# A change to a kernel

A Trainium2 kernel in Tile. Each change is traced through the code before it is run; then its result is given, and at the end why.

## The inputs

From the reference program:

~~~python
D_MODEL = 2048
BATCH = 1
SEQ = 256
DEPTH = 2
GRID_W = 64
CTX_LEN = 256
MIX_WIDTH = D_MODEL
RET_WIDTH = D_MODEL // 4
RET_HEAD_DIM = 128
RET_HEADS = RET_WIDTH // RET_HEAD_DIM
RET_CHUNK = 128
RET_GN_EPS = 1e-5
MLA_WIDTH = D_MODEL // 2
MLA_V = 128
MLA_HEADS = MLA_WIDTH // MLA_V
MLA_NOPE = 128
MLA_ROPE = 64
Q_LORA = D_MODEL // 4
KV_LORA = D_MODEL // 8
ATTN_BLOCK = 128
ROPE_BASE = 10000.0
MLA_SCALE = (MLA_NOPE + MLA_ROPE) ** -0.5
RWKV_WIDTH = D_MODEL // 4
RWKV_HEAD = 64
RWKV_HEADS = RWKV_WIDTH // RWKV_HEAD
RWKV_LORA = 64
RWKV_FEAT = 3 * RWKV_WIDTH + 4 * RWKV_LORA
RWKV_GN_EPS = 64e-5
IN_WIDTHS = (RET_WIDTH, RET_WIDTH, RET_WIDTH, RET_WIDTH,
             Q_LORA, KV_LORA, MLA_ROPE, MLA_WIDTH,
             RWKV_FEAT, RWKV_WIDTH)
N_IN = sum(IN_WIDTHS)
ALPHA = (2 * DEPTH) ** 0.25
OUT_INIT = (8 * DEPTH) ** -0.25
LN_EPS = 1e-5
RMS_EPS = 1e-6
F32 = jnp.float32
kernel_name = 'hybrid_ret_mla_rwkv7_diffusion_block'
~~~

The reference program's inputs, by name, type and shape:

~~~text
x: float32 [1, 256, 2048]
c: float32 [1, 2048]
ctx: float32 [1, 256, 2048]
c_ctx: float32 [2048]
w_ada: float32 [2, 2048, 6144]
b_ada: float32 [2, 6144]
w_in: float32 [2, 2048, 6208]
ret_decay_logit: float32 [2, 2, 4]
ret_gn_g: float32 [2, 512]
mla_q_norm_g: float32 [2, 512]
mla_w_uq: float32 [2, 512, 1536]
mla_kv_norm_g: float32 [2, 256]
mla_w_ukv: float32 [2, 256, 2048]
rwkv_shift_mu: float32 [2, 2, 1792]
rwkv_w0: float32 [2, 2, 512]
rwkv_w2: float32 [2, 2, 64, 512]
rwkv_a0: float32 [2, 2, 512]
rwkv_a2: float32 [2, 2, 64, 512]
rwkv_k_k: float32 [2, 512]
rwkv_k_a: float32 [2, 512]
rwkv_r_k: float32 [2, 8, 64]
rwkv_gn_g: float32 [2, 512]
w_out: float32 [2, 2048, 2048]
ln_g: float32 [2, 2048]
ln_b: float32 [2, 2048]
~~~

## The kernel

This version passes the check below. Parts that the changes do not touch are left out, as marked.

~~~python
import math
from contextlib import ExitStack
import numpy as np
import concourse.bass as bass
import concourse.tile as tile
from concourse import mybir
from concourse._compat import with_exitstack
F32 = mybir.dt.float32
BF16 = mybir.dt.bfloat16
F32R = mybir.dt.float32r
AF = mybir.ActivationFunctionType
ALU = mybir.AluOpType
AX = mybir.AxisListType
PSUM = bass.MemoryType.PSUM
DRAM = bass.MemoryType.DRAM
L = 2
D = 2048
KT = D // 128
T = 512
NCTX = 256
N_IN = 6208
ALPHA = (2 * L) ** 0.25
LN_EPS = 1e-5
RMS_EPS = 1e-6
RET_EPS = 1e-5
RW_EPS = 64e-5
MLA_SCALE = 192 ** -0.5
RET_SCALE = 128 ** -0.5
CDEC = math.exp(-0.5)
FILL = [
    dict(zq=0.7, end0=17.28, a0=3.38, a1=0.7, ada=2.41, begin=3.59, sq=2.6, nr=8.0, z0=5.0,
         gram=0.7, tp=0.4, inv0=0.7, inv1=14.0, inv2=15.0, pA=1.2, pB=1.2, xy=0.6, u=0.5, zp=0.5,
         kr=8.65, rss=3.69, rms=7.04, pj=1.74, rope=3.02, s0=5.05, s=0.47, av=1.41, s1=1.5, end=5.5, ret0=0.85,
         ret=2.09),
    dict(zq=0.2, end0=15.71, ada=6.79, begin=9.04, sq=1.32, nr=8.31, z0=5.0, gram=0.5, tp=0.3,
         inv0=0.7, inv1=14.0, inv2=17.0, pA=1.2, pB=1.2, xy=0.68, u=0.45, zp=0.55, kr=9.24, rss=1.71, rms=3.8,
         pj=0.14, rope=2.75, s0=3.42, s=0.0, av=0.0, s1=0.49, end=0.82, ret0=0.45, ret=1.57),
]
NRAW = 9
HPO = 300
RP = True
NHI = 4
SUBE = ((1,), (1,))
GRAN = 3
MOVE = 0
YE = 10
DUTY = 0.9
RES = 5
YA = 4
CUT = 1
APRE = 1
BEFORE = (12, 0)
ADQ = 0.3
NLATE = 3
NADA = 1
XR = 2
START = ((0, 2), (2, 4), (4, 8), (8, 12), (12, 16))
NLN = 0
NORM = (0, 1, 2)
NK = 2
NSTG = 3
LAG = 1
C_RQ, C_RK, C_RV, C_RG = 0, 512, 1024, 1536
C_CQ, C_CKV, C_KR, C_MG = 2048, 2560, 2816, 2880
C_FEAT, C_WG = 3904, 5696
CST = {}
# ... lines 67 to 71 left out
NCST = _off
def shape_constants():
    c = np.zeros((128, NCST), np.float32)
    def put(name, a):
        o, e = CST[name]
        c[: a.shape[0], o:o + a.shape[1]] = a
# ... lines 78 to 96 left out
    put("val", np.tile(np.array([[-CDEC / 2, CDEC / 2, RMS_EPS, -0.5, 0, 0, 0, 0]]), (128, 1)))
# ... lines 98 to 102 left out
PR = {}
# ... lines 104 to 108 left out
NPR = _off
KORDER = list(range(12, 16)) + list(range(4, 12)) + list(range(0, 4))
PRSRC = ("rwkv_w0", "rwkv_a0", "rwkv_k_k", "rwkv_k_a", "rwkv_r_k", "rwkv_gn_g", "mla_q_norm_g", "mla_kv_norm_g",
         "ret_gn_g", "ln_g", "ln_b", "b_ada")
def layouts(I):
    cols = [I["c"].reshape(KT, 128), I["c_ctx"].reshape(KT, 128)]
    for l in range(L):
        cols += [I["rwkv_shift_mu"][l].reshape(-1, 128)]
        cols += [I[n][l].reshape(-1, 128) for n in PRSRC]
    prm = np.ascontiguousarray(np.concatenate(cols, 0).T)
    xt = np.concatenate([I["ctx"][0], I["x"][0]], 0)
    xt = np.ascontiguousarray(xt.reshape(T, KT, 128).transpose(2, 1, 0))
    return prm, xt
@with_exitstack
def hybrid_kernel(ctx, tc, I, out, dbg=None, layers=L):
# ... lines 124 to 126 left out
    TT = nc.vector.tensor_tensor
    TS = nc.vector.tensor_scalar
    STT = nc.vector.scalar_tensor_tensor
    mm = nc.tensor.matmul
    def copy_a(o, i):
        act(out=o, in_=i, func=AF.Copy)
    manual = tc.manual_schedule(engines={mybir.EngineType.PE})
    manual.__enter__()
    cp = ctx.enter_context(tc.tile_pool(name="const", bufs=1))
    hp = ctx.enter_context(tc.tile_pool(name="hy", bufs=1))
    wp = ctx.enter_context(tc.tile_pool(name="w", bufs=3))
    stp = ctx.enter_context(tc.tile_pool(name="stg", bufs=NSTG))
    dr = ctx.enter_context(tc.tile_pool(name="scr", bufs=1, space=DRAM))
    pm = ctx.enter_context(tc.tile_pool(name="pmain", bufs=3, space=PSUM))
    psm = ctx.enter_context(tc.tile_pool(name="psm", bufs=4, space=PSUM))
    pa = ctx.enter_context(tc.tile_pool(name="pa", bufs=1, space=PSUM))
    def pbank(shape, name="sm"):
        return psm.tile(shape, F32, tag="sm", name=name)
    cst = cp.tile([128, CST["mkf"][0]], F32, name="cst")
    masks = cp.tile([128, 2, 128], BF16, name="masks")
    def K(name, n=128):
        o, e = CST[name]
        return cst[:n, o:e]
    idn = K("idn")
    def val(i):
        o, _ = CST["val"]
        return cst[:, o + i:o + i + 1]
    scv = cp.tile([128, KT + 15, 2], F32, name="scv")
    adaT = [cp.tile([128, 48, 2], F32, name=f"adaT{l}") for l in range(L)]
    prm = cp.tile([128, 2 * KT + L * NPR], F32, name="prm")
# ... lines 157 to 159 left out
    dpr = [cp.tile([128, 48], F32, name=f"dpr{l}") for l in range(L)]
    with tc.tile_pool(name="ini", bufs=1) as ip:
        m32 = ip.tile([128, 256], F32, name="m32")
# ... lines 163 to 165 left out
        cth = ip.tile([128, 2, KT], F32, name="cth")
        act(out=cth, in_=ct, func=AF.Tanh, scale=0.5)
        STT(out=cth, in0=cth, scalar=1.0, in1=ct, op0=ALU.add, op1=ALU.mult)
# ... lines 169 to 172 left out
            def pr(name):
                o, e = PR[name]
                return p[:, o:e]
# ... lines 176 to 184 left out
    def ret_decay(mp, l):
        lg = cp.tile([128, 8], F32, name=f"lg{l}")
        nc.sync.dma_start(out=lg, in_=I["ret_decay_logit"][l].rearrange("d h -> (d h)").unsqueeze(0)
                            .to_broadcast([128, 8]))
        e, q, z2, s = (mp.tile([128, 8], F32, tag=f"lg{i}", name=f"lg{i}", bufs=1) for i in range(4))
        TS(out=e, in0=lg, scalar1=-1.0, scalar2=None, op0=ALU.mult)
        TT(out=e, in0=e, in1=lg, op=ALU.min)
        act(out=e, in_=e, func=AF.Exp)
        TS(out=q, in0=e, scalar1=2.0, scalar2=None, op0=ALU.add)
        nc.vector.reciprocal(out=q, in_=q)
        TT(out=q, in0=q, in1=e, op=ALU.mult)
        TT(out=z2, in0=q, in1=q, op=ALU.mult)
        nc.vector.memset(s, 1.0 / 19)
        for n in (17, 15, 13, 11, 9, 7, 5, 3, 1):
            TT(out=s, in0=s, in1=z2, op=ALU.mult)
            TS(out=s, in0=s, scalar1=1.0 / n, scalar2=None, op0=ALU.add)
        TT(out=s, in0=s, in1=q, op=ALU.mult)
        TS(out=q, in0=lg, scalar1=0.0, scalar2=None, op0=ALU.min)
        STT(out=lg, in0=s, scalar=-2.0, in1=q, op0=ALU.mult, op1=ALU.add)
        return lg
    with tc.tile_pool(name="dec", bufs=1) as ip:
        decays = [ret_decay(ip, l) for l in range(layers)]
    def prc(l, name, i):
        o, _ = PR[name]
        return prT[l][:, o + i:o + i + 1]
    def dpc(l, i):
        return dpr[l][:, i:i + 1]
    def split(raw, pool, bufs, sub):
        hi = pool.tile([128, raw.shape[1], raw.shape[2]], F32R, tag="whi", name="whi", bufs=bufs)
        lo = pool.tile([128, raw.shape[1], raw.shape[2]], F32R, tag="wlo", name="wlo", bufs=bufs)
        act(out=hi, in_=raw, func=AF.Copy)
        sub.tensor_tensor(out=lo, in0=raw, in1=hi.bitcast(F32), op=ALU.subtract)
        return [(hi[:, q, :], lo[:, q, :]) for q in range(raw.shape[1])]
    def stream(src, kn, cn, pool):
        h = 512 // cn
        res = []
        for i in range(0, kn, h):
            raw = pool.tile([128, h, cn], F32, tag="raw", name="raw", bufs=2)
            o = 0
            for s, n in src:
                dma(out=raw[:, :, o:o + n], in_=s[:, i:i + h])
                o += n
            res += split(raw, pool, 2, nc.vector)
        return res
# ... lines 229 to 232 left out
    def piece(src, prep, use):
        pieces.append((src, prep, use))
    def ahead(i, store, which, n, make):
        c = 0
        for j in range(i, min(len(pieces), i + 40)):
            if (pieces[j][1] is not None) == which:
                if j not in store:
                    make(j)
                c += 1
                if c == n:
                    return
    def units():
        i = 0
        while True:
            def load(j, tag, bufs):
                src = pieces[j][0]
                loaded[j] = wp.tile([128, src.shape[1], src.shape[2]], F32, tag=tag, name=tag, bufs=bufs)
                dma(out=loaded[j], in_=src)
            def prepare(j):
                ready[j] = pieces[j][1](loaded[j])
# ... lines 253 to 264 left out
    def prepare_loaded(load, prepare):
        def f(j):
            if j not in loaded:
                load(j, "raw", NRAW - NHI + 1)
            prepare(j)
        return f
    mainline = units()
    looking = [False]
    def look():
        looking[0] = True
        next(mainline)
    def settle(us):
        for d in deferred:
            d[0] -= us
        while True:
            d = [d for d in deferred if d[0] <= 0]
            if not d:
                return
            deferred.remove(d[0])
            d[0][1]()
    def defer(what, fn, tag=None):
        deferred.append([FILL[now[0]][what] if isinstance(what, str) else what, fn, tag])
    def flush(tag=None):
        for d in deferred:
            if tag is None or d[2] == tag:
                d[0] = 0.0
        settle(0.0)
    def M(what):
        credit[0] += FILL[now[0]][what] if isinstance(what, str) else what
        while credit[0] > 0:
            t = next(mainline)
            if t == 0.0:
                settle(credit[0])
                credit[0] = 0.0
                return
            credit[0] -= t
            settle(t)
    def run_to(mark):
        n = marks[mark] if isinstance(mark, str) else mark
        limit[0] = max(limit[0], n)
        while pos[0] < n:
            settle(next(mainline))
    def allow(mark):
        limit[0] = max(limit[0], marks[mark])
    def mm3(ps, ah, al, bh, bl, first, last):
        mm(ps, lhsT=ah, rhs=bh, start=first, stop=False)
        mm(ps, lhsT=ah, rhs=bl, start=False, stop=False)
        mm(ps, lhsT=al, rhs=bh, start=False, stop=last)
    def split_act(dst_h, dst_l, src):
        act(out=dst_h, in_=src, func=AF.Copy)
        TT(out=dst_l, in0=src, in1=dst_h.bitcast(F32), op=ALU.subtract)
    def sc(k):
        return scv[:, k:k + 16, :].rearrange("p k a -> p (k a)")
    def ada_part(ps):
        part = stp.tile([128, 512], F32, tag="stg", name="apart")
        copy_a(part[:, :ps.shape[1]], ps)
        return part
    def ada_end(l, f0, ps, part, n=4, which=None):
        for q in which or range(n):
            nc.tensor.transpose(ps[:, 128 * q:128 * q + 128], part[:, 128 * q:128 * q + 128], idn)
        if which and which[-1] < n - 1:
            return
        o = PR["bada"][0] + f0
        s4 = stp.tile([128, 4, 2], F32, tag="s4", name="s4", bufs=1)
        nc.vector.tensor_reduce(out=s4[:, :n], in_=ps[:, :128 * n].rearrange("p (q g u) -> p q u g", g=4, u=32)[:, :, 0:2],
                                axis=AX.X, op=ALU.add)
        TT(out=adaT[l][:, f0:f0 + n, :], in0=s4[:, :n],
           in1=prT[l][:, o:o + n].unsqueeze(2).to_broadcast([128, n, 2]), op=ALU.add)
    def ada_first(l, f0, n, xp):
        cn = 128 * n
        ps = pa.tile([128, 512], F32, tag="pa", name="adap", bufs=1)
        wv = I["w_ada"][l].rearrange("(k p) c -> p k c", p=128)
        h = 2048 // cn
        for kc in range(0, KT, h):
            raw = xp.tile([128, h, cn], F32, tag="xraw", name="xraw", bufs=4)
# ... lines 340 to 351 left out
    def ada_pieces(l, b):
        wv = I["w_ada"][l].rearrange("(k p) c -> p k c", p=128)
        st = {}
        def use(raw, k):
            if k == 0:
                flush("ada")
                st["ps"] = pa.tile([128, 512], F32, tag="pa", name="adap", bufs=1)
            for g in range(4):
                mm(st["ps"][32 * g:32 * g + 32, :], lhsT=sc(k + g), rhs=raw[:, g], start=(k == 0),
                   stop=(k == KT - 4))
            if k == KT - 4:
                part = ada_part(st["ps"])
                for q in range(4):
                    defer(FILL[now[0]]["ada"] + ADQ * q, lambda q=q: ada_end(l, 4 * b, st["ps"], part, 4, (q,)), "ada")
            yield 0.9
        return [(wv[:, k:k + 4, b * 512:b * 512 + 512], None, lambda raw, k=k: use(raw, k)) for k in range(0, KT, 4)]
    def sub_engine(l):
        return lambda k: (nc.vector, nc.gpsimd)[SUBE[l][k % len(SUBE[l])]]
    scr = {}
    for n, k in (("g", 16), ("cq", 4), ("ckv", 2), ("kr", 1), ("rq", 4), ("rk", 4), ("rv", 4), ("yr", 4), ("ya", 8), ("yw", 4)):
        for l in range(layers):
            scr[n, l] = dr.tile([k, 128, T], F32, name=f"s_{n}{l}")
    x1s = dr.tile([2, 128, D], F32, name="x1s")
    gates = [dr.tile([KT, 2, 128], F32, name=f"gates{l}") for l in range(layers)]
    state = {}
    def group(l, pairs, steps, sub, held=0, part=False):
        wv = I["w_in"][l].rearrange("(k p) c -> p k c", p=128)
        ps, acc = {}, {}
        def use(st, p, k0, cn):
            o = 0
            for i, (w, lat, ev) in enumerate(pairs[p][1]):
# ... lines 383 to 385 left out
                if k0 == k1:
                    shape = [128, T - a]
                    ps[p, i] = pbank(shape, "pmx") if p < held else pm.tile(shape, F32, tag="pm", name="pm")
                for q, (hi, lo) in enumerate(st):
                    k = k0 + q
                    H = state["H", l][k]
# ... lines 392 to 398 left out
                if k == k2 - 1:
# ... lines 400 to 402 left out
                    elif k1 == 0:
                        acc[p, i] = state["part"].tile([128, T - a], F32, tag=f"ac{p}{i}", name="pacc", bufs=1)
# ... lines 405 to 420 left out
    def feat_specs(l, hf):
        last = l == L - 1
        specs = []
        for n in range(3):
            def ev(j, n=n):
                return lambda: ev_feat(l, 4 * n + 2 * hf + j, state["ft", l, hf][n][:, j])
            specs.append((C_FEAT + 512 * n + 256 * hf, [(128, last and n == 0, ev(j)) for j in range(2)]))
        return specs
    def spaced(x):
        return 4 * int(x) + int(4 * min(1.0, (x - int(x)) / DUTY))
    def plan():
        for l in range(layers):
# ... lines 433 to 437 left out
            def proj(name, *pairs):
                for p in pairs:
                    seq.extend((name, pc) for pc in group(l, [p], [(0, KT)], sub_engine(l)))
            def tiles(name, n, w=128, lat=False, sc_=1.0):
                return [[(w, lat, lambda i=i + q, l=l: ev_scr(name, l, i, scale=sc_, w=w)) for q in range(min(2, n))]
                        for i in range(0, n, 2)]
# ... lines 444 to 505 left out
    def new_H(k, name):
        return (hp.tile([128, T], F32R, tag=f"Hh{k}", name=name), hp.tile([128, T], F32R, tag=f"Hl{k}", name=name))
    def make_H(l, z, k, sca, sft):
        if isinstance(z, list):
            ps = pm.tile([128, T], F32, tag="pm", name="hT")
            for t in range(4):
                nc.tensor.transpose(ps[:, t * 128:(t + 1) * 128], z[t][:, k * 128:(k + 1) * 128], idn)
        else:
            ps = z
        H = new_H(k, "H")
        state.setdefault(("H", l), {})[k] = H
        hf = stp.tile([128, T], F32, tag="stg", name="hf")
        for g, sl in ((1, slice(0, NCTX)), (0, slice(NCTX, T))):
            TS(out=hf[:, sl], in0=ps[:, sl], scalar1=sca[:, k, g:g + 1], scalar2=sft[:, k, g:g + 1], op0=ALU.mult,
               op1=ALU.add)
        split_act(H[0], H[1], hf)
    def ev_scr(name, l, i, lat=False, scale=1.0, w=128):
        def f(ps):
            n = ps.shape[1]
            s = stp.tile([128, T], F32, tag="stg", name="stg")
            act(out=s[:w, :n], in_=ps, func=AF.Copy, scale=scale)
            nc.sync.dma_start(out=scr[name, l][i, :w, T - n:], in_=s[:w, :n])
        return f
    def ev_gate(l, i):
        def f(ps):
            n = ps.shape[1]
            t = stp.tile([128, T], F32, tag="stg", name="gth")
            s = stp.tile([128, T], F32, tag="stg", name="stg")
            act(out=t[:, :n], in_=ps, func=AF.Tanh, scale=0.5)
            STT(out=s[:, :n], in0=t[:, :n], scalar=1.0, in1=ps, op0=ALU.add, op1=ALU.mult)
            nc.sync.dma_start(out=scr["g", l][i, :, T - n:], in_=s[:, :n])
        return f
    def ev_feat(l, i, dst, tanh=False):
        def f(ps):
            n = ps.shape[1]
            psv = ps.rearrange("p (s t) -> p s t", t=NCTX)
            dv = dst[:, T - n:].rearrange("p (s t) -> p s t", t=NCTX)
            act(out=dv, in_=psv, func=AF.Copy, scale=dpc(l, i))
            e = NCTX - 1
            STT(out=dv[:, :, 1:], in0=psv[:, :, :e], scalar=prc(l, "mu0", i), in1=dv[:, :, 1:], op0=ALU.mult,
                op1=ALU.add)
            STT(out=dv[:, :, :e], in0=psv[:, :, 1:], scalar=prc(l, "mu1", i), in1=dv[:, :, :e], op0=ALU.mult,
                op1=ALU.add)
            if tanh:
                act(out=dst, in_=dst, func=AF.Tanh)
        return f
    def rwkv(rp, l, last):
        twl, al = state["lora", l]
        hs = lambda h: slice(64 * h, 64 * h + 64)
        v4 = lambda ap: ap.rearrange("p (c t) -> p c t", t=64)
        chain = lambda: tc.high_priority(offset=HPO)
        half, Z = {}, [None, None]
        def open_half(hf):
            run_to(f"lora{l}" if hf == 0 else f"fB{l}")
            kF = state["ft", l, hf][1]
            h = half[hf] = dict(kk=rp.tile([128, 2, T], F32, tag="kkF", name="kkF", bufs=1),
                                w2=rp.tile([128, 2, 256], F32, tag="w2t", name="w2t", bufs=1), sq=[])
            for q, src in ((0, "rwkv_w2"), (1, "rwkv_a2")):
                nc.sync.dma_start(out=h["w2"][:, q, :],
                                  in_=I[src][l].rearrange("d r c -> (d r) c")[:, 256 * hf:256 * hf + 256])
            for j in range(2):
                sq = rp.tile([128, T], F32, tag="tb", name="sq", bufs=6)
                act(out=sq, in_=kF[:, j], func=AF.Square, scale=prc(l, "kk", 2 * hf + j))
                h["sq"].append(sq)
        def key_norms(hf):
            h = half[hf]
            ss = pbank([128, 2, 4, 2], "ss")
            for j in range(2):
                for t in range(4):
                    mm(ss[:, j, t], lhsT=h["sq"][j][:, 128 * t:128 * t + 128], rhs=K("blk")[:, 0:128:64], start=True,
                       stop=True)
            h["rn"] = rp.tile([128, 2, 4, 2], F32, tag="rn", name="rn", bufs=1)
            TS(out=h["rn"], in0=ss, scalar1=2.0, scalar2=1e-24, op0=ALU.mult, op1=ALU.max)
            nc.gpsimd.tensor_tensor(out=h["rn"], in0=h["rn"], in1=val(3).to_broadcast([128, 16]), op=ALU.pow)
        def unit_keys(hf, j):
            kF, h = state["ft", l, hf][1], half[hf]
            nr = pbank([128, T], "nr")
            for t in range(4):
                for p in range(2):
                    mm(nr[64 * p:64 * p + 64, 128 * t:128 * t + 128],
                       lhsT=h["rn"][:, j, t, p:p + 1].to_broadcast([128, 64]), rhs=idn, start=True, stop=True)
            STT(out=h["kk"][:, j], in0=kF[:, j], scalar=prc(l, "kk", 2 * hf + j), in1=nr, op0=ALU.mult,
                op1=ALU.mult)
        class Segment:
            def __init__(self, n):
                self.n, (self.hf, self.seg) = n, divmod(n, 2)
                self.need = not (last and self.seg == 0)
                self.NY = 128 if self.need else 64
                self.s0 = self.seg * NCTX
                self.sg = slice(self.s0, self.s0 + NCTX)
                self.c0 = 2 * self.hf
                self.F = state["ft", l, self.hf]
                self.AR, self.pC, self.bf = {}, {}, {}
        def prepare(S, d, j):
            rF, kF, vF = S.F
            h = half[S.hf]
            if d not in S.AR:
                S.AR[d] = rp.tile([128, 2, 4, 128], F32, tag="AR", name="AR", bufs=3)
                S.pC[d] = rp.tile([128, 2, 4], F32, tag="pC", name="pC", bufs=4)
# ... lines 605 to 611 left out
            th = rp.tile([128, 2, NCTX], F32, tag="tb", name="th", bufs=6)
            act(out=fwd(th[:, 0]), in_=z[:, 0], func=AF.Tanh, scale=0.5, bias=dpc(l, 14 + 4 * d + c))
            act(out=fwd(th[:, 1]), in_=z[:, 1], func=AF.Tanh, scale=0.5, bias=dpc(l, 22 + 4 * d + c))
            w = rp.tile([128, 2, 4, 65], F32, tag="w", name="w", bufs=2)
# ... lines 616 to 627 left out
            PT = nc.gpsimd.tensor_tensor if RP else TT
# ... lines 629 to 634 left out
            bf = S.bf[d, j] = rp.tile([128, 4, 2, 64], F32, tag="tb", name="bf", bufs=6)
# ... lines 636 to 644 left out
        ORDER = [(d, j) for d in range(2) for j in range(2)]
        def grams(S, d, j):
            ar, bf, mk, NY = S.AR[d], S.bf[d, j], masks[:, d], S.NY
            gps = [pbank([128, 4, 128], "gram") for p in range(2)]
            for i in range(4):
                for p in range(2):
                    hsl = slice(64 * p, 64 * p + 64)
                    mm(gps[p][:, i, :NY], lhsT=bf[hsl, i].rearrange("p a t -> p (a t)"),
                       rhs=ar[hsl, j, i, :NY], start=True, stop=True)
            for p in range(2):
                with chain():
                    TT(out=S.G[:, d, :, 2 * j + p, :NY], in0=gps[p][:, :, :NY],
                       in1=mk[:, :NY].unsqueeze(1).to_broadcast([128, 4, NY]), op=ALU.mult)
        def token_major(S, d, j):
            bf = S.bf[d, j]
            tp = pbank([128, 4, 128], "bkT")
            for i in range(4):
                nc.tensor.transpose(tp[:, i], bf[:, i].rearrange("p a t -> p (a t)"), idn)
            act(out=S.BK[d][:, :, j, :], in_=tp, func=AF.Copy)
        def inverse_blocks(S):
            Gr = S.G.rearrange("p d i h c -> p (d i h) c")
            Mt = {}
            for n in (1, 0):
                m = rp.tile([128, 16, 32], F32, tag="tb", name="Mt", bufs=6)
                for b in range(2):
                    bs = slice(32 * b, 32 * b + 32)
                    with chain():
                        nc.vector.transpose(out=m[bs], in_=Gr[bs, :, 32 * b + 16 * n:32 * b + 16 * n + 16]
                                            .rearrange("p r t -> p t r"))
                        copy_a(m[64 + 32 * b:96 + 32 * b], m[bs])
                Mt[n] = m
            W32 = rp.tile([128, 16, 32], F32, tag="bs", name="S", bufs=1)
            with chain():
                nc.gpsimd.memset(W32, 0.0)
                for q in range(2):
                    nc.gpsimd.memset(W32[64 * q:64 * q + 64].rearrange("p a b -> p (a b)")[:, q:512:34], 1.0)
            with chain():
                for s in range(31, 0, -1):
                    r0 = s // 2
                    n = 16 - r0
                    tmp = rp.tile([128, 256], F32, tag="W", name="stmp", bufs=4)
                    h = (s // 2 if s > 1 else 0) if CUT else 0
                    parts = [(h, s), (0, h)] if h else [(0, s)]
                    tvs = [tmp[:, n * a:n * b].rearrange("p (a b) -> p a b", b=b - a) for a, b in parts]
                    for tv, (a, b) in zip(tvs, parts):
                        TT(out=tv, in0=W32[:, r0:, s:s + 1].to_broadcast([128, n, b - a]),
                           in1=Mt[s // 16][:, s % 16:s % 16 + 1, a:b].to_broadcast([128, n, b - a]), op=ALU.mult)
                    for tv, (a, b) in zip(tvs, parts):
                        TT(out=W32[:, r0:, a:b], in0=W32[:, r0:, a:b], in1=tv, op=ALU.add)
                for b in range(2):
                    bs = slice(32 * b, 32 * b + 32)
                    for q in range(2):
                        nc.vector.transpose(out=Gr[bs, :, bs].rearrange("p r t -> p t r")[:, q::2],
                                            in_=W32[64 * q + 32 * b:64 * q + 32 * b + 32])
        def inverse_rest(S):
            Gr = S.G.rearrange("p d i h c -> p (d i h) c")
            lo, hi = slice(0, 32), slice(32, 64)
            TA = [rp.tile([128, 16, 32], F32, tag="tb", name="TA", bufs=6) for d in range(2)]
# ... lines 703 to 705 left out
            def quadrants(name, product, target):
                ps = [pbank([128, 8, 32], name) for d in range(2)]
                qs = [slice(32 * c, 32 * c + 32) for c in range(4)]
                for k in range(8):
                    for c in range(4):
                        lhs, rhs = product(8 * c + k)
                        mm(ps[c // 2][qs[c], k], lhsT=lhs, rhs=rhs, start=True, stop=True)
                with chain():
                    for n in range(2):
                        copy_a(target(n), ps[0][qs[n]])
                        nc.vector.tensor_copy(out=target(2 + n), in_=ps[1][qs[2 + n]])
                M(name)
            quadrants("pA", lambda r: (Gr[lo, r, hi], TA[r // 16][lo, r % 16]),
                      lambda c: TA[c // 2][hi, 8 * (c % 2):8 * (c % 2) + 8])
            quadrants("pB", lambda r: (TA[r // 16][hi, r % 16], Gr[hi, r, hi]),
                      lambda c: Gr[lo, 8 * c:8 * c + 8, hi])
        def scan(S, hook):
            rF, kF, vF = S.F
            s0, need, AR, BK, pC = S.s0, S.need, S.AR, S.BK, S.pC
            G = [S.G[:, d] for d in range(2)]
            Y = S.Y = rp.tile([128, 4, 256], F32, tag="Y", name="Y", bufs=1)
            Zc = rp.tile([128, 2, 2, 128], F32, tag="bs", name="Zc", bufs=1)
            xyt = pbank([128, 2, 256], "xy")
            xy = [xyt[:, d] for d in range(2)]
            uz = [pbank([128, 512], "uz") for d in range(2)]
            W = [None, None]
            def values(d, i):
                flat = vF.rearrange("p j t -> p (j t)")
                for j in range(2):
                    a = T * j + s0 + 64 * (3 - i if d else i)
                    if a:
                        nc.tensor.transpose(uz[d][:, 128 * j:128 * j + 128], flat[:, a - 64:a + 64], idn)
                    else:
                        mm(uz[d][64:128, 128 * j:128 * j + 128], lhsT=flat[:, 0:64], rhs=idn, start=True, stop=True)
                W[d] = rp.tile([128, 256], F32, tag="W", name="W", bufs=4)
                with chain():
                    nc.vector.tensor_copy(out=W[d][64:128], in_=uz[d][64:128, 0:256])
            halves = (slice(0, 64), slice(64, 128)) if need else (slice(0, 64),)
            def from_values(d, i):
                for h in range(4):
                    for r in halves:
                        mm(xy[d][r, hs(h)], lhsT=G[d][64:128, i, h, r], rhs=W[d][64:128, hs(h)],
                           start=(h == 0 and d == 0), stop=(Z[d] is None and h == 3 and d == 1 and r.start == 0))
            def decayed(d, i):
                with chain():
                    nc.gpsimd.tensor_tensor(out=Zc[:, d], in0=Z[d],
                                            in1=pC[d][:, :, i:i + 1].to_broadcast([128, 2, 128]), op=ALU.mult)
# ... lines 753 to 757 left out
            M("zp")
            for d in range(2):
                from_values(d, 0)
            for i in range(4):
                for d in range(2):
                    if Z[d] is not None:
                        for j in range(2):
                            for r in halves:
                                mm(xy[d][r, 128 * j:128 * j + 128], lhsT=AR[d][:, j, i, r], rhs=Z[d][:, j, :],
                                   start=False, stop=(d == 1 and j == 1 and r.start == 0))
                with chain():
                    copy_a(Y[0:64, i % 2::2, :], xyt[0:64])
                hook(f"A{i}")
                M("xy")
                for d in range(2):
                    for h in range(4):
                        mm(uz[d][0:64, hs(h)], lhsT=G[d][0:64, i, h, 0:64], rhs=Y[0:64, 2 * d + i % 2, hs(h)],
                           start=True, stop=True)
                    with chain():
                        copy_a(W[d][0:64], uz[d][0:64, 0:256])
                M("u")
                if not (S.seg == 1 and i == 3):
                    for d in range(2):
                        zp = uz[d][:, 256:384].rearrange("p (j e) -> p j e", j=2)
                        for h in range(4):
                            j, p = divmod(h, 2)
                            mm(zp[hs(p), j], lhsT=BK[d][:, i, j, hs(p)], rhs=W[d][:, hs(h)], start=True, stop=True)
                        Zn = Zb[d][i % 2]
                        with chain():
                            for h in range(4):
                                j, p = divmod(h, 2)
                                if Z[d] is None:
                                    TS(out=Zn[hs(p), j, hs(p)], in0=zp[hs(p), j], scalar1=pC[d][hs(p), j, i:i + 1],
                                       scalar2=None, op0=ALU.mult)
                                else:
                                    STT(out=Zn[hs(p), j, hs(p)], in0=zp[hs(p), j], scalar=pC[d][hs(p), j, i:i + 1],
                                        in1=Zc[hs(p), d, j, hs(p)], op0=ALU.mult, op1=ALU.add)
                        Z[d] = Zn
                        if i < 3:
                            decayed(d, i + 1)
                if need:
                    for d in range(2):
                        for h in range(4):
                            mm(xy[d][64:128, hs(h)], lhsT=G[d][0:64, i, h, 64:128], rhs=W[d][0:64, hs(h)], start=False,
                               stop=(d == 1 and h == 3))
                    for d in range(2):
                        c = 3 - i if d else i
                        if i < 2:
                            copy_a(Y[64:128, c], xy[d][64:128])
                        else:
                            TT(out=Y[64:128, c], in0=Y[64:128, c], in1=xy[d][64:128], op=ALU.add)
# ... lines 809 to 816 left out
        def norm(S):
# ... lines 818 to 820 left out
            sm = rp.tile([128, 4, 16], F32, tag="gst", name="gst", bufs=1)
            mean, var, rs = sm[64:128, 0], sm[64:128, 1], sm[64:128, 2]
            PT = nc.gpsimd.tensor_tensor if RP else TT
# ... lines 824 to 826 left out
            for n in range(0, 16, 8):
                y2 = rp.tile([128, 8, 64], F32, tag="tb", name="y2", bufs=6)
# ... lines 829 to 833 left out
            S.rkk = stp.tile([128, 2, NCTX], F32, tag="rkk", name="rkk", bufs=1)
# ... lines 835 to 837 left out
        def finish(S):
            vF, Y, sg, rkk, c0 = S.F[2], S.Y, S.sg, S.rkk, S.c0
            yp = pbank([128, 2, 256], "yT")
            for j in range(2):
                for c in range(4):
                    nc.tensor.transpose(yp[:, j, 64 * c:64 * c + 64], Y[64:128, c, 128 * j:128 * j + 128],
                                        idn[64:128, 64:128])
            bp = pbank([128, 2, NCTX], "bp")
            for j in range(2):
                mm(bp[:, j], lhsT=K("blk"), rhs=rkk[:, j], start=True, stop=True)
            TT(out=rkk, in0=vF[:, :, sg], in1=bp, op=ALU.mult)
            for j in range(2):
                STT(out=rkk[:, j], in0=yp[:, j], scalar=dpc(l, 38 + c0 + j), in1=rkk[:, j], op0=ALU.mult,
                    op1=ALU.add)
            nc.sync.dma_start(out=scr["yw", l][c0:c0 + 2, :, sg].rearrange("k p t -> p k t"), in_=rkk)
        Zb = None
# ... lines 854 to 860 left out
        S, before = Segment(0), None
# ... lines 862 to 864 left out
        for n in range(4):
            if S.seg == 0:
                Z[:] = [None, None]
                Zb = [[rp.tile([128, 2, 128], F32, tag=f"Zb{d}{q}", name=f"Zb{d}{q}") for q in range(2)]
                      for d in range(2)]
                for d in range(2):
                    for q in range(2):
                        nc.gpsimd.memset(Zb[d][q], 0.0)
            S.G = rp.tile([128, 2, 4, 4, 128], F32, tag="G", name="G", bufs=1)
            S.BK = [rp.tile([128, 4, 2, 128], F32, tag="BK", name="BK", bufs=2) for d in range(2)]
            copies = []
            for d, j in ORDER:
                grams(S, d, j)
                copies.append(lambda d=d, j=j: token_major(S, d, j))
                M("gram")
                if len(copies) > 1:
                    copies.pop(0)()
                M("tp")
            if before:
                norm(before)
            inverse_blocks(S)
            M("inv0")
            copies.pop()()
            M("inv1")
            if before:
# ... lines 890 to 893 left out
            if N:
                us = [lambda d=d, j=j: prepare(N, d, j) for d, j in ORDER]
                if N.seg:
                    todo = dict(zip(("A0", "A1", "A2", "B2"), us))
                else:
                    todo = dict(zip(("B1", "A2", "B2", "A3"), us))
                    todo["S"] = lambda: open_half(N.hf)
                    todo["A0"] = lambda: key_norms(N.hf)
                    todo["B0"] = lambda: unit_keys(N.hf, 0)
                    todo["A1"] = lambda: unit_keys(N.hf, 1)
            scan(S, lambda at: todo[at]() if at in todo else None)
            before = S if S.need else None
            S = N
# ... lines 907 to 909 left out
    def reload(mp, name, l, i0, n, tag, lat=False, w=128, bufs=1):
        a = NCTX if lat else 0
        t = mp.tile([128, n, T], F32, tag=tag, name=tag, bufs=bufs)
        nc.sync.dma_start(out=t[:w, :, a:], in_=scr[name, l][i0:i0 + n, :w, a:].rearrange("k p t -> p k t"))
        return t
    def gated_y(mp, l, Y, i, lat):
        a = NCTX if lat else 0
        k = KORDER[i]
        Y[i] = new_H(i, "Y")
        slot = i
        name, i = ("yr", k) if k < 4 else (("ya", k - 4) if k < 12 else ("yw", k - 12))
        yf = reload(mp, name, l, i, 1, "yl", lat, bufs=4)[:, 0, a:]
        g = reload(mp, "g", l, k, 1, "gl", lat, bufs=4)[:, 0, a:]
        def product():
            TT(out=yf, in0=yf, in1=g, op=ALU.mult)
            split_act(Y[slot][0][:, a:], Y[slot][1][:, a:], yf)
        return product
    def mla(mp, l, last):
        a = NCTX if last else 0
        rot = mp.tile([128, 640], F32, tag="rot", name="rot", bufs=1)
        nc.sync.dma_start(out=rot, in_=I["rot"])
        def tmp(name):
            return mp.tile([128, T], F32, tag="Pm", name=name, bufs=4)
# ... lines 933 to 935 left out
        def pair(n, tag):
            return [mp.tile([128, n, T], F32R, tag=tag + p, name=tag + p, bufs=1) for p in ("h", "l")]
        def rope(x):
            lt = x[:, NCTX:]
            sw = pbank([128, NCTX], "sw")
            mm(sw, lhsT=rot[:, 0:128], rhs=lt, start=True, stop=True)
            t = mp.tile([128, NCTX], F32, tag="half", name="ropet", bufs=2)
            TT(out=t, in0=sw, in1=rot[:, 384:640], op=ALU.mult)
            TT(out=lt, in0=lt, in1=rot[:, 128:384], op=ALU.mult)
            TT(out=lt, in0=lt, in1=t, op=ALU.add)
        M("kr")
        rope(kr)
        krh, krl = (mp.tile([128, T], F32R, tag="kr" + p, name="kr" + p, bufs=1) for p in ("h", "l"))
        split_act(krh, krl, kr)
        ones = mp.tile([128, NCTX], F32, tag="half", name="ones", bufs=2)[:, 0:128]
# ... lines 951 to 953 left out
        def kn_weights(h0):
            return stream([(ukv[:, :, h0 + h, 0:128], 128) for h in range(2)], 2, 256, mp)
# ... lines 956 to 981 left out
        def project(h0):
# ... lines 983 to 991 left out
            qrs = [mp.tile([128, T], F32R, tag=f"qrs{h}", name=f"qrs{h}", bufs=1) for h in range(2)]
            def queries(ps, st, h):
                for k in range(4):
                    mm3(ps[:, a:], st[k][0][:, 128 * h:128 * h + 128], st[k][1][:, 128 * h:128 * h + 128],
                        qh[:, k, a:], ql[:, k, a:], k == 0, k == 3)
# ... lines 997 to 1001 left out
            def rotary():
                rope(qr)
                for h in range(2):
                    hs, os = slice(64 * h, 64 * h + 64), slice(64 - 64 * h, 128 - 64 * h)
                    act(out=qrs[h][hs, a:], in_=qr[hs, a:], func=AF.Copy)
                    TT(out=qrs[h][os, a:], in0=qr[hs, a:], in1=qrs[h][hs, a:].bitcast(F32), op=ALU.subtract)
# ... lines 1008 to 1018 left out
            v = [mp.tile([128, 4, 2, 128], F32R, tag="v" + p, name="v" + p, bufs=1) for p in ("h", "l")]
# ... lines 1020 to 1034 left out
        def scores(h, lat, qt):
# ... lines 1036 to 1046 left out
            stt = mp.tile([128, 4], F32, tag="sst", name="sst", bufs=3)
# ... lines 1048 to 1056 left out
        for h0 in range(0, 8, 2):
            nextp = project(h0 + 2) if h0 < 6 else iter(())
            def idle(n, what):
                for _ in range(n):
                    next(nextp, None)
                M(what)
# ... lines 1063 to 1065 left out
            for n, (h, lat) in enumerate(blocks):
# ... lines 1067 to 1074 left out
                PT = [mp.tile([128, 4, NCTX], F32R, tag="PT" + p, name="PT" + p, bufs=1) for p in ("h", "l")]
# ... lines 1076 to 1092 left out
                yo = mp.tile([128, NCTX], F32, tag="half", name="yo", bufs=2)
# ... lines 1094 to 1098 left out
    def retention(mp, l, last):
        a = NCTX if last else 0
        lg = decays[l]
        dst = mp.tile([128, 4, 640], F32, tag="dst", name="dst", bufs=1)
# ... lines 1103 to 1105 left out
        def head(h):
            E = mp.tile([128, 2, 640], F32, tag="E", name="E", bufs=1 if last else 2)
# ... lines 1108 to 1110 left out
            Dm = mp.tile([128, 2, T], F32, tag="Dm", name="Dm", bufs=2)
# ... lines 1112 to 1122 left out
            v = mp.tile([128, 4, 128], F32, tag="rvt", name="rvt", bufs=2)
            copy_a(v, vp)
            SD = mp.tile([128, 2, T], F32, tag="SD", name="SD", bufs=2)
            SL = mp.tile([128, 2, NCTX], F32, tag="SL", name="SL", bufs=2)
# ... lines 1127 to 1136 left out
            st = mp.tile([128, 4, 8], F32, tag="rst", name="rst", bufs=2)
            yn = mp.tile([128, 4, 128], F32, tag="ryn", name="ryn", bufs=2)
# ... lines 1139 to 1158 left out
            yo = mp.tile([128, T], F32, tag="yo", name="yo", bufs=2)
# ... lines 1160 to 1176 left out
    def out_proj(zp, l, last):
        Y, z, own = {}, {}, {}
        tts = (2, 3) if last else (0, 1, 2, 3)
        def second(pool):
            own["p"] = pool
            z.update({t: pool.tile([128, D], F32, tag=f"z{t}", name=f"z{t}", bufs=1) for t in tts})
            own["bst"] = pool.tile([128, 4, 4, 6], F32, tag="lst", name="lst", bufs=1)
            own["mv"] = pool.tile([128, 4, 4], F32, tag="lmv", name="lmv", bufs=1)
            return own["mv"]
        gb, acc, xr, late = {}, {}, {}, []
        def gate_row():
            ps = pbank([32, 128], "gT")
            nc.tensor.transpose(ps, adaT[l][:, 32:48, :].rearrange("p f g -> p (f g)"), idn)
            row = own["p"].tile([32, 128], F32, tag="grow", name="grow", bufs=1)
            copy_a(row, ps)
            nc.sync.dma_start(out=gates[l].rearrange("f g p -> (f g) p"), in_=row)
        def use(st, cb, i):
# ... lines 1194 to 1196 left out
            if i == 0:
                if cb == 0:
                    flush("ada")
                for n, t in enumerate(tts):
                    if last:
                        acc[cb, t] = [pm, pm, pm, pa, psm, psm, psm, psm][2 * cb + n].tile(
# ... lines 1203 to 1205 left out
                    elif n == 3:
                        acc[cb, t] = pa.tile([128, 512], F32, tag="pa", name="acc")
                    else:
                        acc[cb, t] = pm.tile([128, 512], F32, tag="pm", name="acc")
            if i == 12:
                for g in ((0,) if last else (0, 1)):
                    gb[cb, g] = own["p"].tile([128, 4, 128], F32, tag=f"gb{g}", name="gb", bufs=2)
                    nc.sync.dma_start(out=gb[cb, g], in_=gates[l][4 * cb:4 * cb + 4, g, :].unsqueeze(0)
                                        .to_broadcast([128, 4, 128]))
                for t in tts:
                    xr[cb, t] = own["p"].tile([128, 512], F32, tag="xr", name="xr", bufs=XR)
# ... lines 1217 to 1241 left out
        def residual(t, cb):
            csl = slice(512 * cb, 512 * cb + 512)
            zz = z[t][:, csl]
            TT(out=zz, in0=acc[cb, t], in1=gb[cb, 1 if t < 2 else 0].rearrange("p f c -> p (f c)"), op=ALU.mult)
            STT(out=zz, in0=xr[cb, t], scalar=ALPHA, in1=zz, op0=ALU.mult, op1=ALU.add)
            nc.vector.bn_stats(out=own["bst"][:, t, cb], in_=zz)
            if cb == 3:
                statistics(t)
        def statistics(t):
            mv = own["mv"]
            nc.vector.bn_aggr(out=mv[:, t, 0:2], in_=own["bst"][:, t].rearrange("p a b -> p (a b)"))
            TS(out=mv[:, t, 1:2], in0=mv[:, t, 1:2], scalar1=LN_EPS, scalar2=None, op0=ALU.add)
            TS(out=mv[:, t, 3:4], in0=mv[:, t, 0:1], scalar1=-1.0, scalar2=None, op0=ALU.mult)
            nc.gpsimd.tensor_tensor(out=mv[:, t, 2:3], in0=mv[:, t, 1:2], in1=val(3), op=ALU.pow)
            nc.gpsimd.tensor_tensor(out=mv[:, t, 3:4], in0=mv[:, t, 3:4], in1=mv[:, t, 2:3], op=ALU.mult)
        def gated(n):
            for product in [gated_y(zp, l, Y, i, last) for i in range(len(Y), n)]:
                product()
        first = [gated_y(zp, l, Y, i, last) for i in range(YA)]
        def gated_first():
            for product in first:
                product()
        state["out", l] = use
        return z, tts, second, gate_row, gated, gated_first
    def normalise(z, tts, mv, cb):
        for i, t in enumerate(tts):
            zz = z[t][:, 512 * cb:512 * cb + 512]
            if i in NORM:
                act(out=zz, in_=zz, func=AF.Identity, scale=mv[:, t, 2:3], bias=mv[:, t, 3:4])
            else:
                TS(out=zz, in0=zz, scalar1=mv[:, t, 0:1], scalar2=mv[:, t, 2:3], op0=ALU.subtract, op1=ALU.mult)
    def ln_affine(zp, l, z, store):
        for c in range(4):
            csl = slice(512 * c, 512 * c + 512)
            gb = zp.tile([128, 2, 512], F32, tag="lgb", name="lgb", bufs=2)
            nc.sync.dma_start(out=gb[:, 0], in_=I["ln_g"][l:l + 1, csl].to_broadcast([128, 512]))
            nc.sync.dma_start(out=gb[:, 1], in_=I["ln_b"][l:l + 1, csl].to_broadcast([128, 512]))
            for t in (2, 3):
                zz = z[t][:, csl]
                TT(out=zz, in0=zz, in1=gb[:, 0], op=ALU.mult)
                nc.gpsimd.tensor_tensor(out=zz, in0=zz, in1=gb[:, 1], op=ALU.add)
                store(t - 2, csl, zz)
    def ln_final(gb, z, mv):
        def piece_of(t, c):
            return z[t][:, 512 * c:512 * c + 512], slice(512 * c, 512 * c + 512)
        def store(t, c):
            dma(out=out[0, 128 * (t - 2):128 * (t - 1), 512 * c:512 * c + 512], in_=z[t][:, 512 * c:512 * c + 512])
# ... lines 1289 to 1302 left out
    def feats(l, fp, hf):
        r = fp.tile([128, 2, T], F32, tag="rF", name="rF")
        k = fp.tile([128, 2, T], F32, tag="kF", name="kF")
        v = fp.tile([128, 2, T], F32, tag="vF", name="vF")
        state["ft", l, hf] = (r, k, v)
    def open_layer(l):
        fpc = tc.tile_pool(name=f"ft{l}", bufs=2)
        fp = fpc.__enter__()
        twl = fp.tile([128, T], F32, tag="twl", name="twl", bufs=1)
        al = fp.tile([128, T], F32, tag="al", name="al", bufs=1)
        state["lora", l] = (twl, al)
        feats(l, fp, 0)
        return fpc, fp
    def layer(l, fpc, fp):
        now[0] = l
        last = l == L - 1
        with tc.tile_pool(name=f"rw{l}", bufs=1) as rp:
# ... lines 1320 to 1327 left out
        with tc.tile_pool(name=f"ml{l}", bufs=1) as mp:
            mla(mp, l, last)
        run_to(f"ret{l}")
        if last:
            with tc.tile_pool(name=f"z{l}", bufs=1) as zp:
# ... lines 1333 to 1337 left out
                with tc.tile_pool(name=f"re{l}", bufs=1) as mp:
# ... lines 1339 to 1343 left out
                with tc.tile_pool(name="fin", bufs=1) as fin:
                    gb = fin.tile([128, 2, D], F32, name="lgf")
# ... lines 1346 to 1352 left out
        ypc = tc.tile_pool(name=f"y{l}", bufs=1, side="right")
# ... lines 1354 to 1358 left out
        with tc.tile_pool(name=f"re{l}", bufs=1) as mp:
# ... lines 1360 to 1362 left out
        with tc.tile_pool(name=f"z{l}", bufs=1) as zp:
# ... lines 1364 to 1369 left out
            def store(i, csl, o):
                nc.sync.dma_start(out=x1s[i, :, csl], in_=o)
            s2 = zp.tile([128, KT, 2], F32, tag="s2", name="s2", bufs=1)
            b2 = zp.tile([128, KT, 2], F32, tag="b2", name="b2", bufs=1)
# ... lines 1374 to 1399 left out
    with tc.tile_pool(name="xin", bufs=1) as xp:
        state["part"] = xp
        for k0, k1 in START:
            limit[0] = marks["first0"] * k0 // KT
            xt = xp.tile([128, 4, T], F32, tag="xt", name="xt", bufs=1)
            ada_first(0, k0, k1 - k0, xp)
            ada_first(0, KT + k0, k1 - k0, xp)
            dma(out=xt[:, :k1 - k0], in_=I["xt"][:, k0:k1])
            run_to(limit[0])
            for k in range(k0, k1):
                make_H(0, xt[:, k - k0], k, adaT[0][:, 16:32], adaT[0][:, 0:16])
        run_to("first0")
    for l in range(layers):
        st = layer(l, *st)
    manual.__exit__(None, None, None)
_INS = ['x', 'ctx', 'w_ada', 'w_in', 'ret_decay_logit', 'mla_w_uq', 'mla_w_ukv', 'rwkv_w2', 'rwkv_a2', 'w_out',
        'ln_g', 'ln_b']
def kernel(**inputs):
    import concourse.bacc as bacc
    from concourse.bass_utils import run_bass_kernel_spmd
    nc = bacc.Bacc("TRN2", target_bir_lowering=False, num_devices=1, dynamic_dma_scratch_size=1024)
    arrays, aps = {}, {}
    cst, dst, rot = shape_constants()
    prm, xt = layouts({n: np.asarray(a) for n, a in inputs.items()})
    for name, a in [(n, inputs[n]) for n in _INS] + [("cst", cst), ("dst", dst), ("rot", rot), ("prm", prm),
# ... lines 1425 to 1427 left out
        aps[name] = nc.dram_tensor(f"in_{name}", a.shape, mybir.dt.from_np(a.dtype), kind="ExternalInput").ap()
    out = nc.dram_tensor("out", (1, 256, D), F32, kind="ExternalOutput").ap()
# ... lines 1430 to 1434 left out
~~~

## The check

Each version is built for the chip and then run in the instruction-level simulator with its race detector on. The run must end, and the outputs must be finite and agree with the reference within bounds. A version can fail by a data race, a semaphore race, a deadlock, NaN or inf, wrong values, a read of memory that it has not written, or a refusal by the build. The simulator fills memory that was never written with NaN and refuses most reads of bytes that still belong to an earlier tile. Tile gives a tile its slot at its first write; tiles of one tag take their slots in the order in which the code first writes them, while other ready work may be reordered; a deadlock over slots is found when the kernel is built. The race detector takes semaphore waits and drains, with what follows from them, as order. Queue order serves between TensorE's matmuls and transposes, except in the row-tile case below; on another engine it does not order a compute instruction's write after an earlier compute instruction's read, whatever the distance. It also counts as data races, when nothing orders them, two engines on one PSUM bank and 32-partition quadrant, reads included; two matmuls from different row tiles of one tiling mode into one bank and quadrant; and two Pool instructions in which different Q7 cores both read or both write the same 16 partitions, the cores being counted from each operand's start partition. A wait on an engine's compute instruction covers its earlier compute instructions. Most reads of SBUF or PSUM bytes last written under another tensor's name are refused, padding included.

## Change 1, to the kernel above

~~~diff
--- before.py
+++ after.py
@@ -202,8 +202,7 @@
         TS(out=q, in0=lg, scalar1=0.0, scalar2=None, op0=ALU.min)
         STT(out=lg, in0=s, scalar=-2.0, in1=q, op0=ALU.mult, op1=ALU.add)
         return lg
-    with tc.tile_pool(name="dec", bufs=1) as ip:
-        decays = [ret_decay(ip, l) for l in range(layers)]
+    decays = []
     def prc(l, name, i):
         o, _ = PR[name]
         return prT[l][:, o + i:o + i + 1]
@@ -724,7 +723,7 @@
             s0, need, AR, BK, pC = S.s0, S.need, S.AR, S.BK, S.pC
             G = [S.G[:, d] for d in range(2)]
             Y = S.Y = rp.tile([128, 4, 256], F32, tag="Y", name="Y", bufs=1)
-            Zc = rp.tile([128, 2, 2, 128], F32, tag="bs", name="Zc", bufs=1)
+            Zc = rp.tile([128, 2, 2, 64], F32, tag="bs", name="Zc", bufs=1)
             xyt = pbank([128, 2, 256], "xy")
             xy = [xyt[:, d] for d in range(2)]
             uz = [pbank([128, 512], "uz") for d in range(2)]
@@ -749,7 +748,7 @@
             def decayed(d, i):
                 with chain():
                     nc.gpsimd.tensor_tensor(out=Zc[:, d], in0=Z[d],
-                                            in1=pC[d][:, :, i:i + 1].to_broadcast([128, 2, 128]), op=ALU.mult)
+                                            in1=pC[d][:, :, i:i + 1].to_broadcast([128, 2, 64]), op=ALU.mult)
             for d in range(2):
                 if Z[d] is not None:
                     decayed(d, 0)
@@ -761,10 +760,11 @@
             for i in range(4):
                 for d in range(2):
                     if Z[d] is not None:
-                        for j in range(2):
+                        for h in range(4):
+                            j, p = divmod(h, 2)
                             for r in halves:
-                                mm(xy[d][r, 128 * j:128 * j + 128], lhsT=AR[d][:, j, i, r], rhs=Z[d][:, j, :],
-                                   start=False, stop=(d == 1 and j == 1 and r.start == 0))
+                                mm(xy[d][r, hs(h)], lhsT=AR[d][hs(p), j, i, r], rhs=Z[d][hs(p), j],
+                                   start=False, stop=(d == 1 and h == 3 and r.start == 0))
                 with chain():
                     copy_a(Y[0:64, i % 2::2, :], xyt[0:64])
                 hook(f"A{i}")
@@ -784,14 +784,12 @@
                             mm(zp[hs(p), j], lhsT=BK[d][:, i, j, hs(p)], rhs=W[d][:, hs(h)], start=True, stop=True)
                         Zn = Zb[d][i % 2]
                         with chain():
-                            for h in range(4):
-                                j, p = divmod(h, 2)
+                            for j in range(2):
                                 if Z[d] is None:
-                                    TS(out=Zn[hs(p), j, hs(p)], in0=zp[hs(p), j], scalar1=pC[d][hs(p), j, i:i + 1],
-                                       scalar2=None, op0=ALU.mult)
+                                    TS(out=Zn[:, j], in0=zp[:, j], scalar1=pC[d][:, j, i:i + 1], scalar2=None, op0=ALU.mult)
                                 else:
-                                    STT(out=Zn[hs(p), j, hs(p)], in0=zp[hs(p), j], scalar=pC[d][hs(p), j, i:i + 1],
-                                        in1=Zc[hs(p), d, j, hs(p)], op0=ALU.mult, op1=ALU.add)
+                                    STT(out=Zn[:, j], in0=zp[:, j], scalar=pC[d][:, j, i:i + 1], in1=Zc[:, d, j],
+                                        op0=ALU.mult, op1=ALU.add)
                         Z[d] = Zn
                         if i < 3:
                             decayed(d, i + 1)
@@ -865,11 +863,8 @@
         for n in range(4):
             if S.seg == 0:
                 Z[:] = [None, None]
-                Zb = [[rp.tile([128, 2, 128], F32, tag=f"Zb{d}{q}", name=f"Zb{d}{q}") for q in range(2)]
+                Zb = [[rp.tile([128, 2, 64], F32, tag=f"Zb{d}{q}", name=f"Zb{d}{q}") for q in range(2)]
                       for d in range(2)]
-                for d in range(2):
-                    for q in range(2):
-                        nc.gpsimd.memset(Zb[d][q], 0.0)
             S.G = rp.tile([128, 2, 4, 4, 128], F32, tag="G", name="G", bufs=1)
             S.BK = [rp.tile([128, 4, 2, 128], F32, tag="BK", name="BK", bufs=2) for d in range(2)]
             copies = []
@@ -1408,6 +1403,8 @@
             run_to(limit[0])
             for k in range(k0, k1):
                 make_H(0, xt[:, k - k0], k, adaT[0][:, 16:32], adaT[0][:, 0:16])
+            if k0 == 8:
+                decays.extend(ret_decay(xp, l) for l in range(layers))
         run_to("first0")
     for l in range(layers):
         st = layer(l, *st)
~~~

### Trace

1. The hunks, in order.
 - Hunk 1: the "dec" pool goes, and `decays = []` takes its place.
 - Hunk 2: `Zc` (pool rp, tag "bs", bufs=1) shrinks from [128,2,2,128] to [128,2,2,64].
 - Hunk 3: `decayed` broadcasts pC to [128,2,64].
 - Hunk 4: the matmuls of AR with Z into `xy[d]` are split from two per d and row range (contraction over 128 partitions) into four per d and row range, with operands `AR[d][hs(p), j, i, r]` and `Z[d][hs(p), j]` over 64 partitions each.
 - Hunk 5: Zn is written for whole partitions, `Zn[:, j]`, two instructions per d where there were four.
 - Hunk 6: `Zb{d}{q}` shrinks to [128,2,64], and its four memsets go.
 - Hunk 7: `ret_decay(xp, l)` runs in the "xin" pool after the START group with k0 == 8.

2. Hunk 1 and hunk 7: is `decays` filled before it is read? START is (0,2),(2,4),(4,8),(8,12),(12,16), so k0 == 8 occurs once, at the fourth group. `decays.extend(...)` then appends two entries. The only printed read is `lg = decays[l]` in `retention`, which is called from `layer`, after the "xin" block. The tags lg0 to lg3 in xp have bufs=1 and [128,8] F32, 32 bytes each. For l=1 the first write of e waits for the last read of the l=0 tile, which precedes it in the code. The final STT of l=0 reads s and q and writes `lg`, a cp tile of its own name, so no cycle appears. The memset writes `s` in full before it is read. These small tiles add 128 bytes before padding; the rest of the xp sum is left out and the growth is small.

3. Hunk 2 and hunk 3: do the shapes agree? `Zc[:, d]` is [128,2,64], `Z[d]` is Zn of [128,2,64], and pC[d][:, :, i:i+1] is [128,2,1] broadcast to [128,2,64]. All are SBUF operands, so Pool may read them. Zc needs 1024 bytes per partition, while the tag "bs" also holds W32 at 16*32*4 = 2048 bytes, so the slot stays 2048. No space is lost.

4. Hunks 5 and 6: is every byte of Zn written before it is read, now that the memset is gone? Zn = Zb[d][i % 2]. For j=0 and 1, the TS or STT writes 128 partitions by 64 columns, the whole tile. The source is `zp = uz[d][:, 256:384]` split as (j e), with e=64. The four matmuls write zp[hs(p), j] for h=0..3, thus (p,j) = (0,0),(1,0),(0,1),(1,1), all 128 partitions of both j. No byte is left over. For the STT, one tensor input is in PSUM and the other, Zc[:, d, j], is in SBUF, both from partition 0, which is legal. Zc is written by `decayed` before it is read: at i=0 with Z None the TS branch runs; then Z is set and `decayed(d, 1)` fills Zc for i=1.

5. Is the smaller Zn the same mathematics? Before, Zn was block diagonal: columns hs(p) of j held data only on partitions hs(p), and zeros elsewhere. The 128-deep product gave for column block p the sum over partitions hs(p). The new product for h=2j+p contracts AR[hs(p)] with Z[hs(p), j] into columns hs(h) = 64h = 128j+64p. These are the same columns. The values would be right if the adds are orderly.

6. Flags of hunk 4: does the group's `start` still hold? `from_values` has start only at h==0 and d==0 for each row range, and xyt is [128,2,256] F32, exactly 2048 bytes, one bank holding d=0 and d=1. The new matmuls all have start=False and add onto set bits. `stop` now falls at d=1, h=3, r.start==0, the last for rows 0..63. The Trainium skill states that the last flag has no effect on hardware. This closes.

7. Hunk 4 again: which part of the array does each matmul use? Take Segment 0, i=1, d=0, need true, halves (0:64, 64:128). Segment 0 has Z None at i=0, so the first trip through these lines is i=1.
 - h=0: p=0, lhsT partitions 0..63, out xy[0][0:64, 0:64], then xy[0][64:128, 0:64].
 - h=1: p=1, lhsT partitions 64..127, out xy[0][0:64, 64:128], then xy[0][64:128, 64:128].
 - h=2: rows 0..63 again, columns 128:192; h=3: rows 64..127, columns 192:256.
 The row position comes from the start partition of lhsT and rhs, so h=0 sits in row tile 0 and h=1 in row tile 64, both of 64 rows by 64 columns, one tiling mode. Both write partitions 0..63 of the single xyt bank, that is quadrants 0 and 1 (and 2 and 3 for the other r).

8. Does something order h=0 before h=1? Both read Z[d][.., 0], written by the one instruction for j=0, so h=1 needs no new wait. A wait on the Vector write of Zn would in any case not cover the completion of h=0 on TensorE. `manual_schedule` covers the PE engine, and no printed line stands between them. Queue order does not serve across row tiles. The page "PSUM" of the Trainium skill says that different row tiles may not access one bank at once and that two such writes into one bank and quadrant raise the collision, with silently wrong sums at small widths. Could Tile insert the wait? It gives two TensorE instructions queue order only and asks for a PSUM tile per row tile. So nothing separates them.

9. Did the former lines avoid this? They used `AR[d][:, j, i, r]` with all 128 rows, no row tile beside another. `grams` does use rows hs(p), but writes gps[p], a separate bank for each p. `from_values` uses rows 64..127 only, and the late product with G[d][0:64] uses rows 0..63 into xy. Between them in one chunk come the copy of xyt to Y by ScalarE, the uz matmuls that read Y, and the copy to W that the late product reads. That chain of waits covers the `from_values` writes, so the old contrast of row tiles was ordered.

10. The middle and last trips: at i=2 and 3, and in segments 1 to 3, the same h=0/h=1 pair recurs. In the last layer's seg 0, halves is only (0:64,), and the pair then still shares quadrants 0 and 1. At d=1 the columns are 256:512, the same bank, so the h=3, d=0 matmul (row 64) and h=0, d=1 (row 0) clash as well.

11. Reuse of Zb at n=2: the tags have one buffer, so the new Zb[d][0] waits for the last reader of the old one, the matmuls of segment 1 at i=3, which read the Zn of i=2. That precedes in the code and needs no later event, so no deadlock follows.

12. Weighing: operands are legal, shapes agree, every byte of Zn and `decays` is written before use, and the arithmetic is unchanged. The one fault is the row-tile pair on the xyt bank in step 7, unordered on every schedule, met in the first scan at i=1. The forecast is a data race of the PSUM bank kind.

Verdict before the run: it fails with a data race (chance of passing: 4 in 100).

### Result

The version failed with a data race.

~~~text
PsumBankConflict: PSUM bank conflict (core 0): PE WRITE(xy_2839) and the earlier PE WRITE(xy_2839) both use PSUM bank 6, partitions 0-31, and nothing orders them: the earlier instruction is PE instruction #1414 and engine PE is only synchronized with PE instructions through #1397. PSUM collision: two Tensor Engine matmuls from different row tiles (stationary operands at SBUF partitions 64 and 0, tiling mode 64x64) write the same PSUM bank quadrant (partitions 0-63 and 0-63) without ordering. The PE array runs different row tiles of one tiling mode concurrently; on trn2 this is NRT error 1004 (PSUM_COLLISION) at 4 or more fp32 columns per matmul and silently wrong sums at 1-2 columns.
Prior Instruction I-2964 :  PE Matmult out=[dt.float32@xy_2839_set+448:[[512, 64], [1, 64]]] in=[dt.float32@W_2940_set+16576:[[256, 64], [1, 64]], dt.float32@G_2225_set+265088:[[4096, 64], [1, 64]]] start_tensor_calc=False stop_tensor_calc=False tile_size=(64, 64) tile_position=(64, 0) 
Current Instruction I-2966 :  PE Matmult out=[dt.float32@xy_2839_set:[[512, 64], [1, 64]]] in=[dt.float32@Zb00_2221_set:[[128, 64], [1, 64]], dt.float32@AR_2001_set+128:[[1024, 64], [1, 64]]] start_tensor_calc=False stop_tensor_calc=False tile_size=(64, 64) tile_position=(0, 0) 
~~~

## Trying a fix

Steps 7 and 8 name the fault class, but the message shows another pair. I-2964 is the `from_values` matmul with `d=1, h=3`, W and G on partitions 64-127, output offset 448 = 256 + 192. I-2966 is the new product with Zb00 and AR on partitions 0-63. Both use tiling mode 64x64 and write xy partitions 0-63. PE is synchronized only through #1397, before #1414. The split of `AR[d][:, j, i, r]` by `hs(p)` set it off; reordering p leaves the clash with `from_values`. A repair must supply 128-deep products, hence block-diagonal Z. Zeroed off-diagonal columns in `uz`, together with a full-width `zp`, supply it while keeping two whole-partition updates per d and no Zb memsets; the decay move stays too. Zc must be wide again.

~~~diff
--- before.py
+++ after.py
@@ -724,8 +724,11 @@
             G = [S.G[:, d] for d in range(2)]
             Y = S.Y = rp.tile([128, 4, 256], F32, tag="Y", name="Y", bufs=1)
-            Zc = rp.tile([128, 2, 2, 64], F32, tag="bs", name="Zc", bufs=1)
+            Zc = rp.tile([128, 2, 2, 128], F32, tag="bs", name="Zc", bufs=1)
             xyt = pbank([128, 2, 256], "xy")
             xy = [xyt[:, d] for d in range(2)]
             uz = [pbank([128, 512], "uz") for d in range(2)]
+            with chain():
+                for d in range(2):
+                    nc.vector.memset(uz[d][:, 256:512], 0.0)
             W = [None, None]
             def values(d, i):
@@ -749,5 +752,5 @@
                 with chain():
                     nc.gpsimd.tensor_tensor(out=Zc[:, d], in0=Z[d],
-                                            in1=pC[d][:, :, i:i + 1].to_broadcast([128, 2, 64]), op=ALU.mult)
+                                            in1=pC[d][:, :, i:i + 1].to_broadcast([128, 2, 128]), op=ALU.mult)
             for d in range(2):
                 if Z[d] is not None:
@@ -761,9 +764,8 @@
                 for d in range(2):
                     if Z[d] is not None:
-                        for h in range(4):
-                            j, p = divmod(h, 2)
+                        for j in range(2):
                             for r in halves:
-                                mm(xy[d][r, hs(h)], lhsT=AR[d][hs(p), j, i, r], rhs=Z[d][hs(p), j],
-                                   start=False, stop=(d == 1 and h == 3 and r.start == 0))
+                                mm(xy[d][r, 128 * j:128 * j + 128], lhsT=AR[d][:, j, i, r], rhs=Z[d][:, j, :],
+                                   start=False, stop=(d == 1 and j == 1 and r.start == 0))
                 with chain():
                     copy_a(Y[0:64, i % 2::2, :], xyt[0:64])
@@ -779,8 +781,8 @@
                 if not (S.seg == 1 and i == 3):
                     for d in range(2):
-                        zp = uz[d][:, 256:384].rearrange("p (j e) -> p j e", j=2)
+                        zp = uz[d][:, 256:512].rearrange("p (j e) -> p j e", j=2)
                         for h in range(4):
                             j, p = divmod(h, 2)
-                            mm(zp[hs(p), j], lhsT=BK[d][:, i, j, hs(p)], rhs=W[d][:, hs(h)], start=True, stop=True)
+                            mm(zp[hs(p), j, hs(p)], lhsT=BK[d][:, i, j, hs(p)], rhs=W[d][:, hs(h)], start=True, stop=True)
                         Zn = Zb[d][i % 2]
                         with chain():
@@ -864,5 +866,5 @@
             if S.seg == 0:
                 Z[:] = [None, None]
-                Zb = [[rp.tile([128, 2, 64], F32, tag=f"Zb{d}{q}", name=f"Zb{d}{q}") for q in range(2)]
+                Zb = [[rp.tile([128, 2, 128], F32, tag=f"Zb{d}{q}", name=f"Zb{d}{q}") for q in range(2)]
                       for d in range(2)]
             S.G = rp.tile([128, 2, 4, 4, 128], F32, tag="G", name="G", bufs=1)
~~~

The products of AR and Z take 128 rows again, so the 64-row-tile pair is gone. Each `uz` tile is 512 fp32 columns, one bank; `zp` fills 256:512. Later matmuls clear written-bits, not the zeroed data, so every Zn block is defined. Zc returns to 2048 bytes, the `W32` size. Risks are the earlier first write of `uz`, a left-out use of columns 384:512, and the moved `ret_decay`, which the first fault hid; they look small. Chance of passing: 84 in 100.

The patched version passed the check.

The run bears out that full-row products remove the clash, and that the zeroed `uz` columns keep their values right; it was not run on a chip. The patch cures the fault. It gives up the compact `Zb`, `Zc` and split products, and adds two `uz` memsets per scan. The cause's "must supply 128-deep products" is too strong: a real wait between row tiles would also order the writes. The `ret_decay` move was not tested alone. Columns 384:512 being free rests partly on left-out lines.

## Why change 1 failed

The rule stands in the message and in the Trainium skill's page "PSUM": two matmuls from different row tiles of one tiling mode may not write one bank and quadrant unordered, and queue order does not serve. Before the change the 128-row product, no row tile of the 64x64 mode, protected these lines. A chip can be harmed: at 64 columns either pair, if it overlaps in time, gives error 1004.

The trace in hindsight. The forecast was right. Steps 7 and 8 decided it: 64-row operands at partitions 0 and 64, one `xyt` bank, and no order between row tiles.

Step 12 is false in "The one fault is the row-tile pair on the xyt bank in step 7". An earlier pair exists, from the end of `from_values` to the first changed product, and that is the pair reported. Step 9 compared `from_values` only with the late `G[d][0:64]` product and missed its new neighbour. The i=0 trip of segment 1 shows it in printed lines.

The h=0/h=1 pair is a likely second clash that no run showed; the patched version removes both. Step 2's call of `retention` from `layer` rests on left-out lines.

To carry over. When a matmul is cut to fewer rows of the array, list each matmul of the same tiling mode into the same PSUM bank and quadrant, the ones issued just before the loop included, and find waits that order any two at different row positions.
